# A change to a kernel

A Trainium2 kernel in raw Bass. Each change is traced through the code before it is run; then its result is given, and at the end why.

## The inputs

From the reference program:

~~~python
D_MODEL = 1024
BATCH = 1
SEQ = 256
DEPTH = 1
N_META = 16
D_SSD = D_MODEL
D_CONF = D_MODEL
D_MIX = D_SSD + D_CONF
SSD_HEADDIM = 64
SSD_HEADS = D_SSD // SSD_HEADDIM
SSD_GROUPS = 4
SSD_HPG = SSD_HEADS // SSD_GROUPS
SSD_STATE = 128
SSD_CONV = 4
SSD_CHUNK = 128
D_XBC = D_SSD + 2 * SSD_GROUPS * SSD_STATE
CONF_KERNEL = 31
D_IN = D_SSD + D_XBC + SSD_HEADS + 2 * D_CONF
PEER_HEADS = 8
PEER_NKEYS = 128
PEER_EXPERTS = PEER_NKEYS * PEER_NKEYS
PEER_DKEY = 256
PEER_TOPK = 16
PEER_BLOCK = 256
EPS = 1e-5
DEPTH_2 = 2
CHUNK = 64
Q_BLOCK = 128
N_MIXERS = 3
NEG_INF = -1e30
REL_BUCKETS = 32
REL_MAX_DIST = 128
REL_HEADS = 16
D_FF = 2816
A_HEADS = 8
A_HD = 64
A_VD = 2 * A_HD
B_HEADS = 16
B_Q_RANK = 256
B_KV_RANK = 256
B_VD = 64
IDX_HEADS = 8
IDX_DIM = 64
TOPK_MAX = 256
C_Q_HEADS = 16
C_KV_HEADS = 2
C_GROUP = C_Q_HEADS // C_KV_HEADS
C_HD = 64
WINDOW = 128
WINDOW_CHUNKS = -(-WINDOW // CHUNK)
C_BEHIND = WINDOW_CHUNKS * CHUNK
_drawn_inputs = setup_inputs
def setup_inputs(seed=0):
    out = dict(first_inputs(seed))
    for name, value in second_inputs(seed + 1).items():
        if name != "x":
            out[name + "_2"] = value
    return out
def setup_inputs(seed=0):
    import zlib
    import numpy as np
    out = dict(_drawn_inputs(seed))
    spreads = {}
    factors = {'ssd_D': 2.938, 'conf_ln_b': 2.92, 'b_q_norm_2': 8.0}
    for name, (base, spread) in spreads.items():
        noise = np.random.default_rng([zlib.crc32(name.encode()), seed]).standard_normal(out[name].shape)
        drawn = base * np.exp(spread * noise) if base else spread * noise
        out[name] = __import__('jax').numpy.asarray(drawn.astype(out[name].dtype))
    for name, factor in factors.items():
        out[name] = (out[name] * factor).astype(out[name].dtype)
    return out
~~~

## The kernel

This version passes the check below. Parts that the changes do not touch are left out, as marked.

~~~python
from contextlib import ExitStack
import numpy as np
import concourse.bass as bass
from concourse import mybir
F32 = mybir.dt.float32
F32R = mybir.dt.float32r
BF16 = mybir.dt.bfloat16
U32 = mybir.dt.uint32
ALU = mybir.AluOpType
ACT = mybir.ActivationFunctionType
AX = mybir.AxisListType.X
P = 128
D = 1024
KD = D // P
SEQ = 256
META = 16
T = META + SEQ
RING = 4
FF_CHUNKS = 2816 // P
SLOT = KD * P
PARTS = 2
# ... lines 22 to 38 left out
GATED_AT = HEADS * TILE_W + 4 * T + TILE_W + 3 * REL + HEADS * P + HEADS
PHASES = [
    ("conf", 16, 8, 16, 4), ("xbc", 16, 8, 16, 4), ("z", 8, 8, 8, 4),
    ("mix_out", 16, 8, 8, 2), ("query", 16, 8, 16, 4),
    ("down", 128, 8, 128, 4), ("up", 128, 8, 0, 4),
    ("ffn1_in", 44, 8, 44, 4), ("ffn1_out", 24, 8, 8, 4),
    ("a_in", 24, 8, 24, 4), ("a_out", 8, 8, 8, 4),
    ("ffn2_in", 44, 8, 44, 4), ("ffn2_out", 24, 8, 8, 4),
    ("ffn3_in", 44, 8, 44, 4), ("ffn3_out", 24, 8, 8, 4),
    ("b_in", 16, 8, 48, 4), ("b_out", 8, 8, 8, 4),
    ("ffn4_in", 44, 8, 44, 4), ("ffn4_out", 24, 8, 8, 4),
]
IN_PARTS = {_name: {"mix_out": 0, "a_out": 0, "b_out": 0, "b_in": 4}.get(_name, _units) for _name, _units, *_ in PHASES}
UNIT0, OUT0, UNITS, SPLIT0 = {}, {}, {}, {}
# ... lines 53 to 59 stand in the diff
VEC = {}
_c = 0
for _name, _n in [("norm_mix", 8), ("ssd_w", 64), ("ssd_b", 16), ("ssd_d", 8), ("ssd_norm", 8),
                  ("conf_w", 8 * CONF_TAPS), ("conf_b", 8), ("ln_g", 8), ("ln_b", 8), ("norm_ffn", 8),
                  ("norm_final", 8), ("dt_bias", 1), ("a_log", 1), ("ln_ffn1", 16), ("ln_mix", 16),
                  ("ln_ffn2", 16), ("qk", 2), ("lam", 4), ("subln", 1), ("latent", 4), ("b_q", 2)]:
    VEC[_name] = _c
    _c += _n
N_VEC = _c
CON = {}
_c = 0
for _name, _n in [("ident", P), ("mean_d", P), ("ones", P), ("mean_256", P), ("mean_64", P),
                  ("mean_128", P), ("upper", P), ("later", P), ("causal", P), ("iota", P), ("eps", 2)]:
    CON[_name] = _c
# ... lines 74 to 102 left out
def build(nc, a, out):
    h_spill = nc.dram_tensor("h_spill", (P, KD, SEQ), F32, kind="Internal").ap()
    bias_rows = nc.dram_tensor("bias_rows", (HEADS, P * REL), F32, kind="Internal").ap()
    with ExitStack() as ctx:
        def sb(name, shape, dt=F32):
            return ctx.enter_context(nc.sbuf_tensor(name, shape, dt))
        def sem(name):
            return ctx.enter_context(nc.semaphore(name))
        with nc.sbuf_tensor("router", [P, KD * T], F32) as router:
            pass
        h = sb("h", [P, KD, T])
        hw_hi = sb("hw_hi", [P, KD, T], F32R)
        hw_lo = sb("hw_lo", [P, KD, T], F32R)
        with nc.sbuf_tensor("hots", [P, KD * T], F32) as hots:
            pass
        with nc.sbuf_tensor("hid_parts", [P, 4, SEQ], F32R) as hid_parts:
            pass
# ... lines 120 to 128 stand in the diff
        top_i = sb("top_i", [P, 2, TOPK], U32)
        top_a = sb("top_a", [P, 2, TOPK], U32)
        ps = ctx.enter_context(nc.psum_tensor("ps", [P, 8, 512], F32))
        ident = con[:, CON["ident"]:CON["ident"] + P]
        def C(name, n=P):
            return con[:, CON[name]:CON[name] + n]
        def V(name, j=0, rows=P):
            return vec[0:rows, VEC[name] + j:VEC[name] + j + 1]
        eps = {EPS_1: con[:, CON["eps"]:CON["eps"] + 1], EPS_2: con[:, CON["eps"] + 1:CON["eps"] + 2]}
        class Carve:
            def __init__(self, base, size):
                self.base, self.at, self.size = base, 0, size
            def __call__(self, *shape):
                n = int(np.prod(shape))
                v = self.base[:, self.at:self.at + n]
                self.at += n
                assert self.at <= self.size, (self.at, self.size)
# ... lines 146 to 154 left out
        def at(v, i):
            if isinstance(i, int):
# ... lines 157 to 160 left out
        unit_done = sem("unit_done")
# ... lines 162 to 167 left out
        def chain(eng, step):
            count = [0]
            def link(ins):
                count[0] += 1
                ins.then_inc(step, 1)
                eng.wait_ge(step, count[0])
            return link
        NORM = {n: i for i, n in enumerate(["mix", "peer", "final", "ffn1", "a", "ffn2", "ffn3", "b", "ffn4"])}
        w_heads = sb("w_heads", [P, KD, 8])
        slot_t = sb("slot_t", [P, 3, SEQ])
        with nc.sbuf_tensor("before", [P, GATED_AT], F32):
            with nc.sbuf_tensor("gated_hi", [P, FF_CHUNKS, T], F32R) as gated_hi:
                with nc.sbuf_tensor("gated_lo", [P, FF_CHUNKS, T], F32R) as gated_lo:
                    pass
        big = sb("big", [P, P * SEQ])
# ... lines 183 to 260 left out
        sel_bf = sb("sel_bf", [P, TILE_W], BF16)
# ... lines 262 to 292 left out
            sem(n) for n in ("lat_ready", "lat_sq", "lat_stat", "lat_std", "lat_done")]
        w_turned, idx_mm, relu_done, sel_ready = [
            sem(n) for n in ("w_turned", "idx_mm", "relu_done", "sel_ready")]
        qa_sq, qa_stat, qa_std, qa_ready, vb_copied = [
            sem(n) for n in ("qa_sq", "qa_stat", "qa_std", "qa_ready", "vb_copied")]
        b_logits, b_soft_in, b_exp, b_p_ready, b_turned, b_copied, b_o_mm, b_o_ready, idx_ready = [
            sem(n) for n in ("b_logits", "b_soft_in", "b_exp", "b_p_ready", "b_turned", "b_copied", "b_o_mm", "b_o_ready", "idx_ready")]
        part_mm, score_step = sem("part_mm"), sem("score_step")
        hi_done = sem("hi_done")
        split_done = sem("split_done")
        hid_hi_done, hid_split, h_spilled, h_back, xn_raw, xn_hi, gated_raw, gated_hi_done, hwf_ready = [
            sem(n) for n in ("hid_hi_done", "hid_split", "h_spilled", "h_back", "xn_raw", "xn_hi", "gated_raw", "gated_hi_done", "hwf_ready")]
        u_stored = [sem("u_stored_0"), sem("u_stored_1")]
        def hid_sq(k):
# ... lines 307 to 321 stand in the diff
        def _(sp):
            def load_unit(name, i, s):
                w = a[name]
                m, c = w.shape[2], w.shape[3]
                src = w[i] if isinstance(i, int) else w[bass.ds(i, 1)].rearrange("a p k c -> (a p) k c")
                sp.dma_start(ring[:, s, 0:m * c], src.rearrange("p k c -> p (k c)")).then_inc(slot_loaded[s], 16)
            def stream(name, first=0, last=None):
# ... lines 329 to 335 stand in the diff
            sp.dma_start(vec[:, :], a["vec"]).then_inc(vec_loaded, 16)
            sp.dma_start(con[:, :], a["con"]).then_inc(con_loaded, 16)
            sp.dma_start(w_heads[:, :, :].rearrange("p k c -> p (k c)"), a["w_heads"]).then_inc(con_loaded, 16)
            sp.dma_start(w_dt.rearrange("p k c -> p (k c)"), a["w_dt"]).then_inc(wdt_loaded, 16)
            for s in range(RING):
                load_unit("conf", s, s)
            stream("conf", 1)
            for name in ("xbc", "z", "mix_out"):
                stream(name)
            sp.wait_ge(hw_ready, 8 * NORM["peer"] + 8)
            sp.dma_start(keys_t.rearrange("p k c -> p (k c)"), a["keys"]).then_inc(keys_loaded, 16)
            sp.wait_ge(acc_free, OUT0["mix_out"] + KD)
            sp.dma_start(h_spill, h[:, :, META:T]).then_inc(h_spilled, 16)
            stream("query")
            stream("down")
            stream("up", 0, 1)
            sp.wait_ge(route_turned, 1)
            sp.wait_ge(h_spilled, 16)
            sp.dma_start(h[:, :, META:T], h_spill).then_inc(h_back, 16)
            sp.dma_start(h[:, :, 0:META], a["meta_2"]).then_inc(meta_loaded, 16)
            stream("up", 1)
            sp.wait_ge(y_acc, 1)
            sp.dma_start(mask[:, 0, :], a["mask"]).then_inc(rel_loaded, 16)
            sp.dma_start(onehot[0:BUCKETS, 0, :], a["onehot"]).then_inc(rel_loaded, 16)
            sp.dma_start(rel_w[0:BUCKETS, 0, :], a["rel"]).then_inc(rel_loaded, 16)
            stream("ffn1_in")
            stream("ffn1_out")
            for name in ("a_in", "a_out", "ffn2_in", "ffn2_out", "ffn3_in", "ffn3_out"):
                stream(name)
# ... lines 365 to 371 stand in the diff
            sp.wait_ge(acc_free, OUT0["ffn4_out"] + KD)
            sp.dma_start(out, h[:, :, META:T]).then_inc(stored, 16)
            sp.wait_ge(stored, 16)
        @block.tensor
        def _(pe):
            def acc_bank(b, n):
                return ps[:, b, 0:n]
            def whole(u_it, s, bank_out, rhs, k0=0, start=True, stop=True):
                pe.wait_ge(slot_loaded[s], u_it * 16)
# ... lines 381 to 394 stand in the diff
            def stats(norm, c0, matrix="mean_d"):
                n = NORM[norm]
                for k in range(KD):
                    pe.wait_ge(sq_ready, 8 * n + k + 1)
                    last = nc.tensor.matmul(ps[:, 4, c0:T], C(matrix), sq[:, k, c0:T], start=k == 0, stop=k == KD - 1)
                last.then_inc(stat_ready, 1)
            def bank_wait(name, i, banks):
                o = OUT0[name] + i
                if o >= 4:
                    pe.wait_ge(acc_free, o - banks + 1 if i >= banks else o - 3 if name in ("xbc", "z") else OUT0[name])
# ... lines 405 to 426 stand in the diff
                pe.wait_ge(acc_free, o0)
                with pe.Fori(0, UNITS[name] // RING) as it:
                    for s in range(RING):
                        if s % 2 == 0:
                            pe.wait_ge(acc_free, it * 2 + (o0 + s // 2 - 1))
                        whole(it + (u0 // RING + 1), s, acc_bank(s // 2, n), rhs, k0=KD * (s % 2),
                              start=s % 2 == 0, stop=s % 2 == 1)
            pe.wait_ge(con_loaded, 32)
            stats("mix", 0)
            pe.wait_ge(hwf_ready, 8)
            pe.wait_ge(wdt_loaded, 16)
            for k in range(KD):
                last = nc.tensor.matmul(ps[0:HEADS, 5, 0:T], w_dt[:, k, :], hw_mix[:, k, :], start=k == 0, stop=k == KD - 1)
# ... lines 440 to 528 left out
            for e in range(KD):
                straight("z", e, normed(META), SEQ, banks=2)
# ... lines 531 to 565 left out
            for t in range(2):
                for b in range(4):
                    i = 4 * t + b
                    pe.wait_ge(acc_free, OUT0["query"] + (16 if t else 4 * b + 4))
# ... lines 570 to 576 left out
            loop_8("down", normed(META), SEQ)
# ... lines 578 to 586 left out
                    pe.wait_ge(gated_hid, n - 1)
                for i in range(4):
                    last = nc.tensor.matmul(ps[:, 6 + b, i * P:(i + 1) * P], hot_b[:, 4 * b + i, :],
                                            hot_a[:, 4 * b + i, :], start=True, stop=True)
                last.then_inc(gates_mm, 1)
            gates(0, 0, True)
            gates(1, 1, True)
            with pe.Fori(1, SEQ // 8) as it:
                gates(it * 2, 0, False)
                gates(it * 2 + 1, 1, False)
            pe.wait_ge(acc_free, OUT0["ffn1_in"])
            pe.wait_ge(gated_hid, SEQ // 4)
            for b in range(4):
                nc.tensor.matmul(ps[:, b, :], zeros, bc(zeros, 1, 4), start=True, stop=False, skip_group_check=True)
# ... lines 601 to 612 stand in the diff
                last = nc.tensor.matmul(ps[:, b, :], zeros, bc(zeros, 1, 4), start=False, stop=True, skip_group_check=True)
            last.then_inc(y_acc, 1)
            stats("final", META)
            pe.wait_ge(cols_ready, 1)
            for hd in range(HEADS):
                for half in range(2):
                    if hd >= 1:
                        pe.wait_ge(u_copied, hd)
                    last = nc.tensor.matmul(ps[:, 5 + half, 0:REL // 2], bias_cols[0:BUCKETS, hd, :],
                                            onehot[0:BUCKETS, 0, half * (REL // 2):(half + 1) * (REL // 2)],
                                            start=True, stop=True)
                last.then_inc(u_mm, 1)
            def ffn(f, c0):
                n = NORM[f"ffn{f}"]
# ... lines 627 to 646 left out
            for half in range(2):
                for c, (t0, n) in enumerate(CHUNKS):
                    i = 3 * half + c
                    pe.wait_ge(acc_free, OUT0["a_in"] + 16 + 4 * half + 4)
# ... lines 651 to 655 left out
            def a_logits(i):
# ... lines 657 to 659 left out
                if i == 0:
                    pe.wait_ge(qk_ready, 16)
                    pe.wait_ge(acc_free, OUT0["a_out"])
# ... lines 663 to 704 left out
            for e in range(KD):
                bank_wait("a_out", e, 4)
                u = UNIT0["a_out"] + e
                whole(u // RING + 1, u % RING, acc_bank(e % 4, T), lambda k: o_a[:, k, :])
            ffn(2, 0)
            ffn(3, 0)
            stats("b", 0)
            pe.wait_ge(hw_ready, 8 * NORM["b"])
            for e in range(4):
                straight("b_in", e, normed(0), T)
            u, o = UNIT0["b_in"] + 4, OUT0["b_in"] + 4
            pe.wait_ge(acc_free, o - 3)
            pe.wait_ge(slot_loaded[u % RING], (u // RING + 1) * 16)
            parts = (hw_hi[:, :, :].bitcast(F32), hw_lo[:, :, :].bitcast(F32))
            for k in range(KD):
                for i, x in enumerate(parts):
                    nc.tensor.matmul(ps[:, 0, 0:T], ring[:, u % RING, k * P:(k + 1) * P], x[:, k, :], start=k + i == 0, stop=k + i == KD)
            pe.wait_ge(acc_free, o - 2)
# ... lines 723 to 729 stand in the diff
                    pe.wait_ge(lat_std, 1)
                for k in range(2):
                    last = nc.tensor.matmul(ps[:, 4, 0:T], C("mean_256"), sq[:, 2 * i + k, :], start=k == 0, stop=k == 1)
                last.then_inc(lat_stat, 1)
            pe.wait_ge(lat_sq, 5)
            pe.wait_ge(lat_std, 2)
            nc.tensor.matmul(ps[:, 4, 0:T], C("mean_64"), sq[:, 4, :], start=True, stop=True).then_inc(lat_stat, 1)
            pe.wait_ge(acc_free, OUT0["b_in"] + 6)
            for t in range(2):
                last = nc.tensor.transpose(ps[:, 5, t * 8:(t + 1) * 8], w_idx[0:8, 0, t * P:(t + 1) * P], ident[0:8, 0:8])
            last.then_inc(w_turned, 1)
            pe.wait_ge(lat_done, 2)
            def up_q(j):
                u = UNIT0["b_in"] + 5 + j
                pe.wait_ge(slot_loaded[u % RING], (u // RING + 1) * 16)
                for b in range(4):
                    o = OUT0["b_in"] + 6 + 4 * j + b
                    pe.wait_ge(acc_free, o - 3)
                    for k in range(2):
                        c0 = (2 * b + k) * P
                        last = nc.tensor.matmul(ps[:, (b + 2) % 4, 0:SEQ], ring[:, u % RING, c0:c0 + P], lat[:, k, META:T],
# ... lines 751 to 757 stand in the diff
            for i in range(8):
                p0 = 64 * (i % 2)
                if i >= 2:
                    pe.wait_ge(relu_done, i - 1)
                q, k = q_idx[p0:p0 + 64, i // 2, :], k_idx[p0:p0 + 64, 0, :]
                b = 6 + i % 2
                nc.tensor.matmul(ps[:, b, 0:TILE_1], q[:, 0:P], k[:, 0:TILE_1], start=True, stop=True)
                nc.tensor.matmul(ps[:, b, TILE_1:TILE_W], q[:, P:SEQ], k, start=True, stop=True).then_inc(idx_mm, 1)
            def q_stat(hd):
                pe.wait_ge(qa_sq, 2 * hd + 2)
                if hd >= 1:
                    pe.wait_ge(qa_std, hd)
                else:
                    pe.wait_ge(lat_std, 3)
# ... lines 772 to 774 left out
            for j in range(1, 10):
                if j < 9:
                    up_q(j)
                if j >= 2:
                    q_stat(2 * (j - 2))
                    q_stat(2 * (j - 2) + 1)
            u = UNIT0["b_in"] + 14
            for k in range(2):
                pe.wait_ge(slot_loaded[(u + k) % RING], ((u + k) // RING + 1) * 16)
            for c, (t0, n) in enumerate(CHUNKS):
                for half in range(2):
                    o = OUT0["b_in"] + 42 + 2 * c + half
                    pe.wait_ge(acc_free, o - 3)
                    for k in range(2):
# ... lines 789 to 795 stand in the diff
                if hd == 0:
                    pe.wait_ge(sel_ready, 1)
                    pe.wait_ge(qa_ready, 2 * HEADS)
                    pe.wait_ge(acc_free, OUT0["b_out"])
                if hd >= 4:
                    pe.wait_ge(b_soft_in, hd - 3)
                b = hd % 4
                for t, (c0, n) in enumerate(((0, TILE_1), (TILE_1, T))):
                    for k in range(2):
                        nc.tensor.matmul(ps[:, b, c0:c0 + n], q_abs[:, 2 * hd + k, t * P:(t + 1) * P], lat[:, 2 + k, 0:n],
                                         start=k == 0, stop=False)
                    last = nc.tensor.matmul(ps[:, b, c0:c0 + n], ident_bf[:, :], sel_bf[:, c0:c0 + n], start=False, stop=True)
                last.then_inc(b_logits, 1)
            def b_value(hd):
# ... lines 810 to 812 left out
                else:
                    pe.wait_ge(acc_free, OUT0["b_out"])
# ... lines 815 to 829 left out
                nc.tensor.matmul(o[:, P:SEQ], v_b[:, 2, e], pb_1[:, hd % 2, SEQ:SEQ + P], start=False, stop=True).then_inc(b_o_mm, 1)
            b_logit(0)
            for hd in range(1, HEADS):
                b_logit(hd)
                b_value(hd - 1)
            b_value(HEADS - 1)
            pe.wait_ge(b_o_ready, KD)
            for e in range(KD):
                bank_wait("b_out", e, 4)
                u = UNIT0["b_out"] + e
                whole(u // RING + 1, u % RING, acc_bank(e % 4, SEQ), lambda k: o_b[:, k, :])
            ffn(4, META)
        @block.vector
        def _(dve):
# ... lines 844 to 853 stand in the diff
                dve.wait_ge(std_ready, n + 1)
                V_.reciprocal(rstd[:, c0:T], std[:, c0:T]).then_inc(rstd_ready, 1)
                dve.wait_ge(rstd_ready, n + 1)
            def gain(base, k, c0):
                g = vec[:, base + k:base + k + 1]
                link(V_.tensor_scalar(hw_hi[:, k, c0:T], h[:, k, c0:T], g, None, ALU.mult))
                V_.scalar_tensor_tensor(hw_lo[:, k, c0:T], h[:, k, c0:T], g, hw_hi[:, k, c0:T].bitcast(F32),
                                        ALU.mult, ALU.subtract).then_inc(hw_ready, 1)
# ... lines 862 to 873 stand in the diff
            def add_three(name, base, c0):
# ... lines 875 to 881 stand in the diff
                        low(name, e + 2)
                    if e % 3 == 2 and base is not None:
                        dve.wait_ge(acc_free, OUT0[name] + j + 1)
                        gain(base, j, c0)
            def add_single(name, base, c0):
                for j in range(KD):
                    V_.tensor_tensor(h[:, j, c0:T], result(name, j, T - c0), h[:, j, c0:T], ALU.add).then_inc(acc_free, 1)
                    dve.wait_ge(acc_free, OUT0[name] + j + 1)
                    gain(base, j, c0)
            dve.wait_ge(h_loaded, 32)
            dve.wait_ge(vec_loaded, 16)
            for k in range(KD):
                V_.tensor_scalar(hw_mix[:, k, :], h[:, k, :], V("norm_mix", k), None, ALU.mult).then_inc(hwf_ready, 1)
# ... lines 895 to 916 left out
            def conv_taps(task):
                j, part = task // 4, task % 4
                if part == 0:
                    link(V_.tensor_scalar(conf[:, j, :], glu[:, j, META:META + SEQ], V("conf_w", j * CONF_TAPS),
                                          V("conf_b", j), ALU.mult, ALU.add))
                for k in range(max(1, 8 * part), min(CONF_TAPS, 8 * part + 8)):
# ... lines 923 to 937 left out
            def xbc_event(i):
                s = i % 4
                V_.tensor_tensor(raw[:, s, SSD_TAPS - 1:], result("xbc", i, T), rstd[:, :], ALU.mult).then_inc(acc_free, 1)
                dve.wait_ge(acc_free, OUT0["xbc"] + i + 1)
# ... lines 942 to 1082 left out
            def step(ins):
                link(ins)
                results[0] += 1
                if results[0] % 7 == 0:
                    low("down", ahead[0])
# ... lines 1088 to 1110 left out
            while ahead[0] % RING != 2:
                low("down", ahead[0])
                ahead[0] += 1
            with dve.Fori(ahead[0] // RING, UNITS["down"] // RING) as it:
                for s in range(RING):
                    low("down", s + 2, it)
# ... lines 1117 to 1125 left out
            def column(row, tok):
                if isinstance(tok, int):
# ... lines 1128 to 1135 left out
            def gate_hidden(n, tok, b):
                dve.wait_ge(gates_mm, n + 1)
                v = (hid[:, :, tok:tok + 4] if isinstance(tok, int) else hid[:, :, bass.ds(tok, 4)]).rearrange("p i t -> p t i")
                V_.tensor_tensor(v, v, ps[:, 6 + b, :].rearrange("p (t i) -> p t i", t=4), ALU.mult).then_inc(gated_hid, 1)
            one_hots(0, 0)
            dve.wait_ge(acc_free, OUT0["up"])
# ... lines 1142 to 1150 left out
            def hidden_low(it, c):
                dve.wait_ge(hid_hi_done, it * 4 + (c + 1))
                b = c % PARTS
# ... lines 1154 to 1157 left out
            with dve.Fori(0, UNITS["up"] // RING - 1) as it:
                for s in range(RING):
                    low("up", s + 2, it)
                    hidden_low(it, s + 2)
            for s in range(UNITS["up"] - RING, UNITS["up"]):
                low("up", s + 2)
                if s + 2 < UNITS["up"]:
# ... lines 1165 to 1167 left out
            for j in range(KD):
                V_.tensor_tensor(h[:, j, META:T], ps[:, j // 2, (j % 2) * SEQ:(j % 2 + 1) * SEQ], h[:, j, META:T],
                                 ALU.add).then_inc(h_ready, 1)
            invert("final", META)
            dve.wait_ge(meta_loaded, 16)
            for j in range(KD):
                V_.scalar_tensor_tensor(h[:, j, META:T], h[:, j, META:T], V("norm_final", j), rstd[:, META:T],
                                        ALU.mult, ALU.mult).then_inc(h_ready, 1)
            dve.wait_ge(rel_loaded, 48)
            V_.tensor_copy(bias_cols[0:BUCKETS, :, :], bc(rel_w[0:BUCKETS, 0, :], 2, P)).then_inc(cols_ready, 1)
            dve.wait_ge(h_ready, 16)
            for k in range(KD):
                gain(VEC["ln_ffn1"], k, 0)
            def ffn(f, c0, base):
# ... lines 1182 to 1192 stand in the diff
                        if s % 2:
                            n = g0 + p + 1
                            dve.wait_ge(acc_free, it * 4 + (OUT0[name] + s + 1))
                            dve.wait_ge(silu_ready, it * 2 + n)
                            V_.tensor_tensor(up_a[:, p, c0:T], up_a[:, p, c0:T], up_b[:, p, c0:T],
                                             ALU.mult).then_inc(gated_raw, 1)
                            dve.wait_ge(gated_raw, it * 2 + n)
                            hi = at(gated_hi, it * 2 + p)[:, c0:T]
                            V_.tensor_copy(hi, up_a[:, p, c0:T]).then_inc(gated_hi_done, 1)
                            dve.wait_ge(gated_hi_done, it * 2 + n)
                            V_.tensor_tensor(at(gated_lo, it * 2 + p)[:, c0:T], up_a[:, p, c0:T], hi.bitcast(F32),
                                             ALU.subtract).then_inc(gated_ready, 1)
                add_three(f"ffn{f}_out", base, c0)
            ffn(1, 0, VEC["ln_mix"])
# ... lines 1207 to 1216 left out
            for e in range(16):
# ... lines 1218 to 1220 left out
                if e == 0:
                    dve.wait_ge(acc_free, OUT0["a_in"] + 16)
# ... lines 1223 to 1273 left out
            copy_o(7)
            for i in range(KD):
                dve.wait_ge(o_std, i + 1)
                link(V_.reciprocal(q_a[:, i, :], q_a[:, i, :]))
                if i == 0:
                    dve.wait_ge(o_copied, 8)
                V_.scalar_tensor_tensor(o_a[:, i, :], o_a[:, i, :], sm[:, 5:6], q_a[:, i, :], ALU.mult, ALU.mult).then_inc(o_ready, 1)
            add_single("a_out", VEC["ln_ffn2"], 0)
            first_lows("ffn2_in")
            ffn(2, 0, VEC["ln_ffn1"] + KD)
            ffn(3, 0, VEC["ln_mix"] + KD)
            invert("b", 0)
            o0 = OUT0["b_in"]
            for e in range(4):
# ... lines 1288 to 1294 stand in the diff
            link(V_.tensor_scalar(g_b[:, 0, :], vec[:, VEC["b_q"]:VEC["b_q"] + 2], 1 / 16, None, ALU.mult))
            for i, (r, parts) in enumerate(((relu[:, 0, 0:T], (0, 1)), (relu[:, 1, 0:T], (2, 3)))):
                dve.wait_ge(lat_std, i + 1)
                link(V_.reciprocal(r, r))
                if i == 0:
                    dve.wait_ge(acc_free, o0 + 6)
                for k in parts:
                    V_.scalar_tensor_tensor(lat[:, k, :], lat[:, k, :], V("latent", k), r, ALU.mult, ALU.mult).then_inc(lat_done, 1)
            dve.wait_ge(lat_std, 3)
            link(V_.reciprocal(sel[:, 0, 0:T], sel[:, 0, 0:T]))
            V_.tensor_tensor(k_idx[:, 0, :], k_idx[:, 0, :], sel[:, 0, 0:T], ALU.mult).then_inc(lat_done, 1)
            dve.wait_ge(w_turned, 1)
            link(V_.tensor_copy(w_tok.rearrange("p t n -> p (t n)"), ps[:, 5, 0:16]))
            def query_result(j, b):
# ... lines 1309 to 1315 stand in the diff
                query_result(0, b)
            TILES = ((0, TILE_1), (TILE_1, TILE_W))
            for i in range(8):
                dve.wait_ge(relu_done, i + 1)
                for t, (a0, a1) in enumerate(TILES):
                    if i == 0:
                        ins = V_.tensor_scalar(sel[:, 0, a0:a1], relu[:, 0, a0:a1], w_tok[:, t, 0:1], None, ALU.mult)
                    else:
                        ins = V_.scalar_tensor_tensor(sel[:, 0, a0:a1], relu[:, i % 2, a0:a1], w_tok[:, t, i:i + 1],
                                                      sel[:, 0, a0:a1], ALU.mult, ALU.add)
                ins.then_inc(score_step, 1)
                dve.wait_ge(score_step, i + 1)
            def norm_heads(hd):
                dve.wait_ge(qa_std, hd + 1)
                r = soft_b[:, hd % 2, 0:SEQ]
                link(V_.reciprocal(r, r))
                for k in range(2):
                    x = q_abs[:, 2 * hd + k, :]
                    V_.scalar_tensor_tensor(x, x, g_b[:, 0, k:k + 1], r, ALU.mult, ALU.mult).then_inc(qa_ready, 1)
            for j in range(1, 9):
                for b in range(4):
                    query_result(j, b)
                if j >= 2:
                    norm_heads(2 * (j - 2))
                    norm_heads(2 * (j - 2) + 1)
            norm_heads(14)
            norm_heads(15)
            for c, (t0, n) in enumerate(CHUNKS):
                for half in range(2):
                    i = 2 * c + half
# ... lines 1346 to 1352 stand in the diff
                for t, (a0, a1) in enumerate(TILES):
                    link(V_.max(top8[:, 0, 8 * t:8 * t + 8], sel[:, 0, a0:a1]))
                for t, (a0, a1) in enumerate(TILES):
                    link(V_.match_replace(sel[:, 0, a0:a1], top8[:, 0, 8 * t:8 * t + 8], sel[:, 0, a0:a1], TAKEN))
            V_.tensor_scalar(sel_bf[:, :], sel[:, 0, :], TAKEN / 2, NEG, ALU.is_gt, ALU.mult).then_inc(sel_ready, 1)
            sb_ = small_b[:, 0, :]
            def b_start(hd):
                dve.wait_ge(b_logits, hd + 1)
                if hd >= 2:
                    dve.wait_ge(b_turned, 2 * (hd - 1))
                c = 8 * (hd % 2)
                for t, (a0, a1) in enumerate(TILES):
                    ins = V_.tensor_tensor_reduce(soft_b[:, hd % 2, a0:a1], ps[:, hd % 4, a0:a1], bias[:, hd, a0:a1],
                                                  1.0, TAKEN, ALU.add, ALU.max, sb_[:, c + t:c + t + 1])
# ... lines 1367 to 1391 left out
        def _(act):
# ... lines 1393 to 1417 left out
            def conf_sigmoid(j):
                act.wait_ge(acc_free, OUT0["conf"] + 2 * j + 2)
# ... lines 1420 to 1440 left out
            def z_silu(e):
                act.wait_ge(acc_free, OUT0["z"] + e + 1)
# ... lines 1443 to 1449 left out
            for e in range(8):
# ... lines 1451 to 1453 left out
                if e < 2:
                    n = CHUNKS[e][1]
                    act.wait_ge(turned, 3 * e + 3)
                    A_(b_tok[0:n, e, :], ps[0:n, 7, :], ACT.Copy).then_inc(btok_done, 1)
# ... lines 1458 to 1474 left out
                act.wait_ge(ln_in, k + 1)
                A_(mix[:, KD + k, :], conf[:, k, :], ACT.Silu, bias=V("ln_b", k), scale=V("ln_g", k)).then_inc(mix_ready, 1)
            high("query", 0)
            high("query", 1)
            squares("peer", META, acc_free, OUT0["mix_out"])
            root("peer", META, EPS_1)
            for e in range(16):
                high("query", e + 2)
            for i in range(8):
                t, b = i // 4, i % 4
                act.wait_ge(s_mm, i + 1)
                A_(scores[:, t, 4 * b:4 * b + 4, :].rearrange("p j k -> p (j k)"), ps[:, 5 + i % 2, :], ACT.Copy).then_inc(s_done, 1)
            def hidden(first, last):
# ... lines 1488 to 1494 stand in the diff
            g = gate.rearrange("p t k -> p (t k)")
            A_(g, g, ACT.Exp).then_inc(gate_exp, 1)
# ... lines 1497 to 1503 stand in the diff
            hidden_high(0, 1)
            with act.Fori(0, UNITS["up"] // RING - 1) as it:
                for s in range(RING):
                    high("up", s + 2, it)
                    hidden_high(it, s + 2)
            for s in range(UNITS["up"] - RING, UNITS["up"]):
                high("up", s + 2)
                if s + 2 < UNITS["up"]:
                    hidden_high(0, s + 2)
            squares("final", META, h_ready, 0)
            root("final", META, EPS_1)
            for hd in range(HEADS):
                act.wait_ge(u_mm, hd + 1)
                if hd >= 2:
                    act.wait_ge(u_stored[hd % 2], 16 * (hd // 2))
                A_(u_rows[:, hd % 2, 0:REL // 2], ps[:, 5, 0:REL // 2], ACT.Copy)
                A_(u_rows[:, hd % 2, REL // 2:REL], ps[:, 6, 0:REL // 2], ACT.Copy).then_inc(u_copied, 1)
# ... lines 1521 to 1528 left out
            def ffn(f, c0):
                root(f"ffn{f}", c0, EPS_2)
                o0 = OUT0[f"ffn{f}_in"]
                with act.Fori(0, FF_CHUNKS // 2) as it:
                    for s in range(RING):
                        high(f"ffn{f}_in", s + 2, it)
                        if s % 2 == 0:
                            p = s // 2
                            act.wait_ge(acc_free, it * 4 + (o0 + 2 * p + 1))
                            A_(up_a[:, p, c0:T], up_a[:, p, c0:T], ACT.Silu).then_inc(silu_ready, 1)
                name = f"ffn{f}_out"
                for e in range(UNITS[name]):
                    if f < 4 or e + 2 < UNITS[name]:
                        high(name, e + 2)
                    if e % 3 == 2 and f < 4:
                        j = e // 3
                        act.wait_ge(acc_free, OUT0[name] + j + 1)
# ... lines 1546 to 1548 left out
            for e in range(8):
                high("a_in", e + 2)
                act.wait_ge(acc_free, OUT0["a_in"] + e + 1)
# ... lines 1552 to 1554 left out
            for i in range(8, 24):
# ... lines 1556 to 1560 left out
                if i < 16:
                    act.wait_ge(acc_free, OUT0["a_in"] + i + 1)
# ... lines 1563 to 1567 left out
            for half in range(2):
                for c, (t0, n) in enumerate(CHUNKS):
                    i = 3 * half + c
                    act.wait_ge(v_turned, i + 1)
                    A_(v_tok[0:n, c, half * 512:(half + 1) * 512], ps[0:n, 5 + i % 2, :], ACT.Copy).then_inc(v_copied, 1)
# ... lines 1573 to 1581 left out
            def a_copy(hd):
                act.wait_ge(p_turned, 2 * hd + 1)
                A_(p_t0[0:META, hd % 2, :], ps[0:META, 4, 0:T], ACT.Copy).then_inc(p_copied, 1)
                act.wait_ge(p_turned, 2 * hd + 2)
                A_(p_t1[:, hd % 2, :], ps[:, 5, 0:SEQ + P], ACT.Copy).then_inc(p_copied, 1)
# ... lines 1587 to 1600 left out
            squares("ffn2", 0, acc_free, OUT0["a_out"])
# ... lines 1602 to 1604 left out
            for e in range(5):
                if e + 2 < IN_PARTS["b_in"]:
                    high("b_in", e + 2)
                act.wait_ge(acc_free, OUT0["b_in"] + e + 1)
# ... lines 1609 to 1622 left out
            for j in range(1, 10):
                if j < 9:
                    for b in range(4):
                        act.wait_ge(acc_free, OUT0["b_in"] + 6 + 4 * j + b + 1)
# ... lines 1627 to 1640 left out
            def b_copy(hd):
                act.wait_ge(b_turned, 2 * hd + 1)
                A_(pb_0[0:META, hd % 2, :], ps[0:META, 4, 0:SEQ], ACT.Copy).then_inc(b_copied, 1)
                act.wait_ge(b_turned, 2 * hd + 2)
                A_(pb_1[:, hd % 2, :], ps[:, 5, 0:SEQ + P], ACT.Copy).then_inc(b_copied, 1)
# ... lines 1646 to 1652 left out
            squares("ffn4", META, acc_free, OUT0["b_out"])
# ... lines 1654 to 1696 left out
def layout(i):
# ... lines 1698 to 1712 left out
    a["down"] = f["peer_w_down"][0].reshape(P, P, KD, P).transpose(0, 3, 2, 1)
    a["up"] = f["peer_w_up"][0].reshape(P, P, KD, P)
# ... lines 1715 to 1753 left out
~~~

## The check

Each version is built for the chip and then run in the instruction-level simulator with its race detector on. The run must end, and the outputs must be finite and agree with the reference within bounds. A version can fail by a data race, a semaphore race, a deadlock, NaN or inf, wrong values, a read of memory that it has not written, or a refusal by the build. The simulator fills memory that was never written with NaN and refuses most reads of bytes that still belong to an earlier tile. The race detector takes semaphore waits and drains, with what follows from them, as order. Queue order serves between TensorE's matmuls and transposes, except in the row-tile case below; on another engine it does not order a compute instruction's write after an earlier compute instruction's read, whatever the distance. It also counts as data races, when nothing orders them, two engines on one PSUM bank and 32-partition quadrant, reads included; two matmuls from different row tiles of one tiling mode into one bank and quadrant; and two Pool instructions in which different Q7 cores both read or both write the same 16 partitions, the cores being counted from each operand's start partition. A wait on an engine's compute instruction covers its earlier compute instructions. Most reads of SBUF or PSUM bytes last written under another tensor's name are refused, padding included.

## Change 1, to the kernel above

~~~diff
--- before.py
+++ after.py
@@ -53,7 +53,7 @@
 _u = _o = _v = 0
 for _name, _units, _m, _outs, _nb in PHASES:
     UNIT0[_name], OUT0[_name], UNITS[_name], SPLIT0[_name] = _u, _o, _units, _v
-    assert _u % RING == 0 and _v % PARTS == 0
+    assert _u % RING == 0
     _u += _units
     _o += _outs
     _v += IN_PARTS[_name]
@@ -120,9 +120,10 @@
         sq = sb("sq", [P, KD, T])
         rstd = sb("rstd", [P, T])
         std = sb("std", [P, T])
+        with nc.sbuf_tensor("ring_lo", [P, RING, SLOT], F32R) as ring_lo:
+            pass
         ring = sb("ring", [P, RING, SLOT])
-        w_hi = sb("w_hi", [P, PARTS, SLOT], F32R)
-        w_lo = sb("w_lo", [P, PARTS, SLOT], F32R)
+        w_hi = sb("w_hi", [P, RING, SLOT], F32R)
         con = sb("con", [P, N_CON])
         vec = sb("vec", [P, N_VEC])
         ident_bf = sb("ident_bf", [P, P], BF16)
@@ -307,15 +308,13 @@
             return glu[:, k, 0:SEQ]
         block = ctx.enter_context(nc.Block())
         def part_high(eng, name, it, c):
-            u, v = UNIT0[name] + c, SPLIT0[name] + c
+            u = UNIT0[name] + c
             eng.wait_ge(slot_loaded[u % RING], (it + (u // RING + 1)) * 16)
-            if not (isinstance(it, int) and it * 4 + v < PARTS):
-                eng.wait_ge(unit_done, it * 4 + (v - 1))
-            nc.scalar.activation(w_hi[:, v % PARTS, :], ring[:, u % RING, :], ACT.Copy).then_inc(hi_done, 1)
+            nc.scalar.activation(w_hi[:, u % RING, :], ring[:, u % RING, :], ACT.Copy).then_inc(hi_done, 1)
         def part_low(eng, name, it, c):
             u, v = UNIT0[name] + c, SPLIT0[name] + c
             eng.wait_ge(hi_done, it * 4 + (v + 1))
-            eng.tensor_tensor(w_lo[:, v % PARTS, :], ring[:, u % RING, :], w_hi[:, v % PARTS, :].bitcast(F32),
+            eng.tensor_tensor(ring_lo[:, u % RING, :], ring[:, u % RING, :], w_hi[:, u % RING, :].bitcast(F32),
                               ALU.subtract).then_inc(split_done, 1)
         CHUNKS = [(0, META), (META, P), (META + P, P)]
         @block.sync
@@ -329,7 +328,7 @@
                 u0, n = UNIT0[name], UNITS[name]
                 with sp.Fori(first, last or n // RING) as it:
                     for s in range(RING):
-                        sp.wait_ge(split_done, it * RING + (u0 + s - RING + 1))
+                        sp.wait_ge(unit_done, it * RING + (u0 + s - RING + 1))
                         load_unit(name, it * RING + s, s)
             sp.dma_start(h[:, :, META:T], a["x"]).then_inc(h_loaded, 16)
             sp.dma_start(h[:, :, 0:META], a["meta"]).then_inc(h_loaded, 16)
@@ -365,7 +364,7 @@
             for i, (part, n) in enumerate([(p, k) for p, n in (("b_lat", 4), ("b_idx", 1), ("b_uq", 9), ("b_uv", 2))
                                            for k in range(n)]):
                 u = UNIT0["b_in"] + i
-                sp.wait_ge(split_done, u - RING + 1)
+                sp.wait_ge(unit_done, u - RING + 1)
                 load_unit(part, n, u % RING)
             for name in ("b_out", "ffn4_in", "ffn4_out"):
                 stream(name)
@@ -381,14 +380,14 @@
                 for k in range(KD):
                     last = nc.tensor.matmul(bank_out, ring[:, s, k * P:(k + 1) * P], rhs(k0 + k),
                                             start=start and k == 0, stop=stop and k == KD - 1)
-                last.then_inc(split_done, 1)
+                last.then_inc(unit_done, 1)
             def split(units, b, bank_out, hi, lo, m=KD, k0=0, start=True, stop=True):
                 pe.wait_ge(split_done, units)
                 for k in range(m):
                     w = slice(k * P, (k + 1) * P)
                     nc.tensor.matmul(bank_out, w_hi[:, b, w], hi(k0 + k), start=start and k == 0, stop=False)
                     nc.tensor.matmul(bank_out, w_hi[:, b, w], lo(k0 + k), start=False, stop=False)
-                    last = nc.tensor.matmul(bank_out, w_lo[:, b, w], hi(k0 + k), start=False, stop=stop and k == m - 1)
+                    last = nc.tensor.matmul(bank_out, ring_lo[:, b, w], hi(k0 + k), start=False, stop=stop and k == m - 1)
                 last.then_inc(unit_done, 1)
             def normed(c0, c1=T):
                 return lambda k: hw_hi[:, k, c0:c1], lambda k: hw_lo[:, k, c0:c1]
@@ -405,22 +404,22 @@
             def straight(name, i, parts, n, banks=4):
                 bank_wait(name, i, banks)
                 u = UNIT0[name] + i
-                split(u + 1, u % PARTS, acc_bank(i % banks, n), *parts)
+                split(SPLIT0[name] + i + 1, u % RING, acc_bank(i % banks, n), *parts)
             def loop_8(name, parts, n):
-                u0, o0 = UNIT0[name], OUT0[name]
+                u0, o0 = SPLIT0[name], OUT0[name]
                 pe.wait_ge(acc_free, o0)
                 with pe.Fori(0, UNITS[name] // RING) as it:
                     for s in range(RING):
                         pe.wait_ge(acc_free, it * 4 + (o0 + s - 3))
-                        split(it * 4 + (u0 + s + 1), s % PARTS, acc_bank(s, n), *parts)
+                        split(it * 4 + (u0 + s + 1), s, acc_bank(s, n), *parts)
             def loop_3(name, parts, n):
-                u0, o0 = UNIT0[name], OUT0[name]
+                u0, o0 = SPLIT0[name], OUT0[name]
                 pe.wait_ge(acc_free, o0)
                 with pe.Fori(0, UNITS[name] // 12) as it:
                     for s in range(12):
                         if s % 3 == 0:
                             pe.wait_ge(acc_free, it * 4 + (o0 + s // 3 - 3))
-                        split(it * 12 + (u0 + s + 1), s % PARTS, acc_bank(s // 3, n), *parts,
+                        split(it * 12 + (u0 + s + 1), s % RING, acc_bank(s // 3, n), *parts,
                               m=(KD, KD, FF_CHUNKS - 2 * KD)[s % 3], k0=KD * (s % 3), start=s % 3 == 0, stop=s % 3 == 2)
             def loop_pair(name, rhs, n):
                 u0, o0 = UNIT0[name], OUT0[name]
@@ -601,12 +600,12 @@
             with pe.Fori(0, UNITS["up"] // RING) as it:
                 for s in range(RING):
                     b = s % PARTS
-                    pe.wait_ge(split_done, it * 4 + (UNIT0["up"] + s + 1))
+                    pe.wait_ge(split_done, it * 4 + (SPLIT0["up"] + s + 1))
                     pe.wait_ge(hid_split, it * 4 + (s + 1))
                     for j in range(KD):
                         w = slice(j * P, (j + 1) * P)
-                        for weight, part in ((w_hi, b), (w_hi, 2 + b), (w_lo, b)):
-                            last = nc.tensor.matmul(ps[:, j // 2, (j % 2) * SEQ:(j % 2 + 1) * SEQ], weight[:, b, w],
+                        for weight, part in ((w_hi, b), (w_hi, 2 + b), (ring_lo, b)):
+                            last = nc.tensor.matmul(ps[:, j // 2, (j % 2) * SEQ:(j % 2 + 1) * SEQ], weight[:, s, w],
                                                     hid_parts[:, part, :], start=False, stop=False, skip_group_check=True)
                     last.then_inc(unit_done, 1)
             for b in range(4):
@@ -723,7 +722,7 @@
             for k in range(KD):
                 for i, x in enumerate(parts):
                     last = nc.tensor.matmul(ps[0:8, 1, 0:SEQ], w_heads[:, k, :], x[:, k, META:T], start=k + i == 0, stop=k + i == KD)
-            last.then_inc(split_done, 1)
+            last.then_inc(unit_done, 1)
             for i in range(2):
                 pe.wait_ge(lat_sq, 2 * i + 2)
                 if i:
@@ -751,7 +750,7 @@
                                                 start=k == 0, stop=k == 1)
                     if b < 3:
                         last.then_inc(part_mm, 1)
-                last.then_inc(split_done, 1)
+                last.then_inc(unit_done, 1)
             up_q(0)
             pe.wait_ge(lat_done, 5)
             pe.wait_ge(acc_free, OUT0["b_in"] + 10)
@@ -789,7 +788,7 @@
                         last = nc.tensor.matmul(ps[0:n, (2 + 2 * c + half) % 4, :], lat[:, 2 + k, t0:t0 + n],
                                                 ring[:, (u + k) % RING, half * 512:(half + 1) * 512], start=k == 0, stop=k == 1)
                     if (c, half) == (2, 1):
-                        last.then_inc(split_done, 2)
+                        last.then_inc(unit_done, 2)
                     else:
                         last.then_inc(part_mm, 1)
             def b_logit(hd):
@@ -844,10 +843,7 @@
             link = chain(dve, dve_step)
             V_ = nc.vector
             def result(name, i, n, banks=4):
-                if IN_PARTS[name] > i:
-                    dve.wait_ge(unit_done, SPLIT0[name] + i + 1)
-                else:
-                    dve.wait_ge(split_done, UNIT0[name] + i + 1)
+                dve.wait_ge(unit_done, UNIT0[name] + i + 1)
                 return ps[:, i % banks, 0:n]
             def invert(norm, c0):
                 n = NORM[norm]
@@ -862,12 +858,11 @@
             def low(name, c, it=0):
                 part_low(V_, name, it, c)
             def first_lows(name):
-                dve.wait_ge(split_done, UNIT0[name])
                 low(name, 0)
                 low(name, 1)
             def add_pair(name, base, c0):
                 for j in range(KD):
-                    dve.wait_ge(split_done, UNIT0[name] + 2 * j + 2)
+                    dve.wait_ge(unit_done, UNIT0[name] + 2 * j + 2)
                     V_.tensor_tensor(h[:, j, c0:T], ps[:, j % 2, 0:T - c0], h[:, j, c0:T], ALU.add).then_inc(acc_free, 1)
                     dve.wait_ge(acc_free, OUT0[name] + j + 1)
                     gain(base, j, c0)
@@ -875,7 +870,7 @@
                 for e in range(UNITS[name]):
                     j = e // 3
                     if e % 3 == 2:
-                        dve.wait_ge(unit_done, SPLIT0[name] + e + 1)
+                        dve.wait_ge(unit_done, UNIT0[name] + e + 1)
                         V_.scalar_tensor_tensor(h[:, j, c0:T], ps[:, j % 4, 0:T - c0], 0.5, h[:, j, c0:T],
                                                 ALU.mult, ALU.add).then_inc(acc_free, 1)
                     if base is not None or e + 2 < UNITS[name]:
@@ -1182,11 +1177,11 @@
                 g0 = FF_CHUNKS * (f - 1)
                 invert(f"ffn{f}", c0)
                 name = f"ffn{f}_in"
-                v0 = SPLIT0[name]
+                u0 = UNIT0[name]
                 with dve.Fori(0, FF_CHUNKS // 2) as it:
                     for s in range(RING):
                         p = s // 2
-                        dve.wait_ge(unit_done, it * 4 + (v0 + s + 1))
+                        dve.wait_ge(unit_done, it * 4 + (u0 + s + 1))
                         V_.tensor_tensor((up_a, up_b)[s % 2][:, p, c0:T], ps[:, s, 0:T - c0], rstd[:, c0:T],
                                          ALU.mult).then_inc(acc_free, 1)
                         low(name, s + 2, it)
@@ -1288,7 +1283,7 @@
                 V_.tensor_tensor(lat[:, e, :], result("b_in", e, T), rstd[:, :], ALU.mult).then_inc(acc_free, 1)
                 if e + 2 < IN_PARTS["b_in"]:
                     low("b_in", e + 2)
-            dve.wait_ge(split_done, UNIT0["b_in"] + 5)
+            dve.wait_ge(unit_done, UNIT0["b_in"] + 5)
             V_.tensor_tensor(k_idx[:, 0, :], ps[:, 0, 0:T], rstd[:, :], ALU.mult).then_inc(acc_free, 1)
             V_.scalar_tensor_tensor(w_idx[0:8, 0, :], ps[0:8, 1, 0:SEQ], 8.0 ** -0.5, rstd[0:8, META:T],
                                     ALU.mult, ALU.mult).then_inc(acc_free, 1)
@@ -1309,7 +1304,7 @@
                 if b < 3:
                     dve.wait_ge(part_mm, 3 * j + b + 1)
                 else:
-                    dve.wait_ge(split_done, UNIT0["b_in"] + 6 + j)
+                    dve.wait_ge(unit_done, UNIT0["b_in"] + 6 + j)
                 dst = q_idx[:, b, :] if j == 0 else q_abs[:, 4 * (j - 1) + b, :]
                 V_.tensor_copy(dst, ps[:, (b + 2) % 4, 0:SEQ]).then_inc(acc_free, 1)
             for b in range(4):
@@ -1346,7 +1341,7 @@
                     if i < 5:
                         dve.wait_ge(part_mm, 27 + i + 1)
                     else:
-                        dve.wait_ge(split_done, UNIT0["b_in"] + 16)
+                        dve.wait_ge(unit_done, UNIT0["b_in"] + 16)
                     V_.tensor_copy(v_b[0:n, c, half * 512:(half + 1) * 512], ps[0:n, (2 + i) % 4, :]).then_inc(acc_free, 1)
             link(V_.tensor_tensor(sel[:, 0, :], sel[:, 0, :], mask[:, 0, :], ALU.add))
             for r in range(DSA_ROUNDS):
@@ -1488,7 +1483,7 @@
                 with act.Fori(first, last) as it:
                     for s in range(RING):
                         high("down", s + 2, it)
-                        act.wait_ge(unit_done, it * RING + (SPLIT0["down"] + s + 1))
+                        act.wait_ge(unit_done, it * RING + (UNIT0["down"] + s + 1))
                         A_(at(hid, it * RING + s), ps[:, s, 0:SEQ], ACT.Gelu).then_inc(acc_free, 1)
             hidden(0, SAFE)
             act.wait_ge(gate_in, 1)
@@ -1497,7 +1492,7 @@
             hidden(SAFE, P // RING)
             def hidden_high(it, c):
                 if not (isinstance(it, int) and it * 4 + c < PARTS):
-                    act.wait_ge(unit_done, it * 4 + (SPLIT0["up"] + c - 1))
+                    act.wait_ge(unit_done, it * 4 + (UNIT0["up"] + c - 1))
                 A_(hid_parts[:, c % PARTS, :], at(hid, it * 4 + c), ACT.Copy).then_inc(hid_hi_done, 1)
             act.wait_ge(gated_hid, SEQ // 4)
             hidden_high(0, 0)
~~~

### Trace

1. Hunks in diff order:
   - The assert loses `_v % PARTS == 0`.
   - `ring_lo` (F32R, [P,4,SLOT]) is opened and closed just before `ring`. `w_hi` grows from 2 to 4 slots and `w_lo` goes.
   - `part_high` indexes `u % RING` and drops its `unit_done` wait. `part_low` writes `ring_lo[:, u % RING]`.
   - SP streams, and the b_in loads, wait on `unit_done`, not `split_done`.
   - `whole`, the b_idx unit, `up_q` and the last b_uv matmul increment `unit_done`. `split` reads `ring_lo`.
   - `straight`, `loop_8`, `loop_3` and the up loop take split counts from `SPLIT0` and slots from RING.
   - DVE `result`, `first_lows`, `add_pair`, `add_three`, `ffn`, b_in, `query_result` and the b_uv copy change waits.
   - ACT `hidden` and `hidden_high` use `UNIT0`.

2. Space and addresses. A slot is 8·128·4 = 4096 bytes per partition. Old `w_hi` + `w_lo` took 2+2 slots = 16384 bytes, and new `w_hi` takes 4 slots = 16384 bytes. `ring_lo` is released before `ring` is taken and has the same 16384 bytes, so it lies exactly over `ring`, slot for slot. The total does not grow.

3. Is the in-place split sound? `eng.tensor_tensor(ring_lo[:, s], ring[:, s], w_hi[:, s].bitcast(F32), ALU.subtract)` reads and writes the same address element by element, fp32 in and 4-byte out. A two-source fp32 op runs at 1×, by the Trainium skill's page on VectorE perf modes, so no second port is writing half a pattern ahead. Both inputs start at partition 0. Output position equals input position, so nothing is overwritten before it is read.

4. Names of the bytes. The DMA writes under `ring`; ACT reads `ring` for the high part; the engine given to `part_low` reads `ring` and then writes `ring_lo`; PE reads `ring_lo`. The next DMA writes `ring` again. A trap would be a partial load: `load_unit` fills only `0:m*c`, while `part_high` reads the whole slot, so a short unit would leave old `ring_lo` bytes in the tail. Each streamed array has one `m, c` for all its units. ffn_out's first unit of a triple uses m = KD = 8, so its array must be 8·128 wide, even for the triple's last unit that uses 6. `down` and `up` are (…, KD, P). `up_q` uses 8 blocks of 128 and b_uv uses 2·512, both 1024. The slots are filled whole.

5. Count of `unit_done`. All increments come from PE, in unit order: `split` one, `whole` one, the up loop one. For b_in: 4 from `straight`, 1 for idx, 9 from `up_q` (j = 0..8), 2 from the final b_uv matmul, giving 16, which equals UNITS. So `unit_done == UNIT0 + i + 1` after unit i. The first five bases are conf 0, xbc 16, z 32, mix_out 40, query 56, then down 72, up 200, ffn1_in 328.

6. Count of `split_done`. Now only `part_low` increments it. SPLIT0: conf 0, xbc 16, z 32, mix_out 40, query 40, down 56, up 184. PE for query unit 0 waits `SPLIT0 + 0 + 1` = 41; the low of query 0 has v = 40 and is the 41st. `up` s = 0, it = 0 waits 185, met by v = 184. For b_in, lows 0..3 only, and b_out adds 0, so ffn4_in starts at b_in's SPLIT0 + 4, matching `IN_PARTS`. PE no longer increments `split_done`; with that the `split_done` wait in `first_lows` has no job left.

7. Slot indices. `_u % RING == 0` is still asserted. `loop_8` uses s = u % 4. `loop_3` uses `s % RING` with 12 units a trip, a multiple of 4. The up loop uses s for weights and b = s % 2 for `hid_parts`. `SPLIT0` parity no longer selects a buffer, so the lost assert protects nothing.

8. Does dropping the wait in `part_high` expose `w_hi`? Take u = 20 (xbc 4), slot 0. SP waits `unit_done` ≥ 17, meaning unit 16 is finished, then loads; ACT waits `slot_loaded[0]` ≥ (0+6)·16 = 96, that load. PE's reads of `w_hi[0]` for unit 16 precede it through the DMA. The low part's read of `w_hi[0]` precedes PE's `split_done` wait. For conf 0..3 there is no earlier user. The Fori form adds `it` to both sides.

9. Can the DMA overwrite a slot in use? Load of u follows unit u-4. For a split unit PE waited on its low, which waited `hi_done`, so ACT's read and the low's read and write are all before. For a whole unit PE itself is the only reader. In conf's stream, it = 1, s = 0 waits 1+0: 4+0-4+1 = 1. The last trip of up, it = 31, s = 3: 124+200+0 = 324 = unit 323 done, loading 327. Correct.

10. Can `slot_loaded` run past a waiter? Load u+4 starts only after unit u is finished, after every wait on load u.

11. Deadlock. High and low run two units ahead. Load e+2 needs PE unit e-2, whose low was issued earlier. Where the units before it are split units too, the old high of split unit v already needed unit v-2 done, so the new need of u-4 is weaker there. SP now blocks on PE rather than on lows: `stream("up", 0, 1)` needs down's units 124..127 computed before `h_back` is issued. PE's last down units need bank releases by ACT's gelu loop, which waits `gate_in`. The `gate_in` producer is not printed, but `h_back` refills h for additions after `y_acc`, and the keys were loaded earlier.

12. Boundary up → ffn1_in. Highs and lows 128 and 129 need loads that SP issues after `y_acc`. On ACT, `hidden_high` 126 and 127 come at s = 124, 125, before high 128 at s = 126; DVE's visible order also puts low 128 after low 127. PE needs neither 128 nor 129 to finish up and raise `y_acc`. No cycle.

13. Boundaries with whole units. ffn2_in unit 0 loads after a_out unit 4, which needs no ffn2_in low; DVE calls `first_lows("ffn2_in")` after `add_single("a_out")`. b_uv's double increment delays b_out units 2 and 3 until `v_b` matmuls are issued and done, and those units are not needed earlier.

14. Result waits. `add_pair` j = 0 waits 40+2 = 42, both mix_out units. `add_three` waits `UNIT0 + e + 1`. `ffn` waits `it*4 + u0 + s + 1`. Gelu waits 72+s+1. `hidden_high` c = 2 waits 200+1 = 201, up unit 0 finished, which frees `hid_parts` 0; `hidden_low` follows through `hid_hi_done`. b_idx waits UNIT0+5, `query_result` UNIT0+6+j, last b_uv UNIT0+16. All name the right unit.

15. Operand rules. `ring_lo` is F32R, written by `part_low` with the rounding that `w_lo` had, and paired with F32R moving parts. Values are unchanged. Unprinted uses of these two semaphores cannot be checked.

16. Weighing. No fault follows from the printed lines. The riskiest new access is `part_low`'s write of `ring_lo` over `ring`; it is closed behind by `eng.wait_ge(hi_done, ...)` and ahead by `sp.wait_ge(unit_done, it * RING + (u0 + s - RING + 1))`. The forecast is a pass.

Verdict before the run: it passes the check (chance of passing: 88 in 100).

### Result

The version passed the check.

## Why change 1 passed

A near version failed with a data race:

~~~text
RaceCondition: Single-core race (core 0)
READ(ring_lo) without proper synchronization with prior op WRITE(ring) that updates slot_loaded_0 to 832, but this READ only waited on slot_loaded_0 >= 816. The prior op is SDMA packets on HWDGE queue of SP (qSPDynamicHW) engines 0,1,2,3,4,5,6,7,8,9,10,11,12,13,14,15 (#214 on engine 0).
Prior Instruction I-379 :  SP DMACopy out=[dt.float32@ring_set:[[4096, 128], [1, 1024]], R64[SP_bcreg0_lo:SP_bcreg0_hi]] in=[dt.float32@in_up_dram_set:R[SP_tmp_377][[1024, 128], [1, 1024]], R64[SP_bcreg0_lo:SP_bcreg0_hi]] queue=qSPDynamicHW mode=Copy oob_is_err=True cce_op=AluOpType.bypass single_packet=False ant_dge_precooked=True  update:S[slot_loaded_0]+=16
[cut]
~~~

From that version to this one:

~~~diff
--- before.py
+++ after.py
@@ -606,5 +606,5 @@
                         w = slice(j * P, (j + 1) * P)
                         for weight, part in ((w_hi, b), (w_hi, 2 + b), (ring_lo, b)):
-                            last = nc.tensor.matmul(ps[:, j // 2, (j % 2) * SEQ:(j % 2 + 1) * SEQ], weight[:, b, w],
+                            last = nc.tensor.matmul(ps[:, j // 2, (j % 2) * SEQ:(j % 2 + 1) * SEQ], weight[:, s, w],
                                                     hid_parts[:, part, :], start=False, stop=False, skip_group_check=True)
                     last.then_inc(unit_done, 1)
~~~

The change most easily breaks where the split parts move from two buffers to the four `ring` slots, in the `up` loop. That loop has two indices: `b = s % PARTS` still selects `hid_parts`, while the weights must follow the slot. `weight[:, s, w]` does this, since `part_low` writes `ring_lo[:, u % RING, :]` and `UNIT0["up"]` = 200 is a multiple of 4.

The near version reads `weight[:, b, w]`. At s = 2 that is slot 0, not slot 2. PE's order for slot 0 comes only from unit 200's load: 16·(200/4 + 1) = 816, the message's value. SP reloads slot 0 for unit 204, raising `slot_loaded_0` to 832, after `unit_done` reaches 4 + (200 + 0 − 4 + 1) = 201. That proves unit 200 finished, but not unit 202, which likely made the reported read. The race names both `ring_lo` and `ring`, confirming that they share bytes.

With `s`, unit 202 reads slot 2, and its reload for unit 206 waits for 203, so unit 202 is done. The rule comes from the code: a slot is released by its own unit's `unit_done`, so no later unit may still read that load. In the kernel before the change, `w_hi[:, b, w]` was right because `w_hi` had two slots. The near version would probably also multiply by another unit's weights; that value was not run.

On a chip. No chip run of this version is shown, and a pass in the simulator leaves that open.

The trace in hindsight. The forecast was right. Step 7 decided it ("The up loop uses s for weights and b = s % 2 for `hid_parts`"), with step 9 giving the release rule, although step 16 put the main risk in the overlay of `ring_lo` on `ring`. Step 4's widths outside `down` and `up` rest on left-out layout lines, step 11 leaves the `gate_in` producer unprinted, and step 12 leaves part of the DVE tail unprinted. The pass settles these doubts for the simulator only.

To carry over. When split buffers go from two slots to the load ring's four, check each reader's index separately from the index of the other operand in the same loop, and check that the count releasing a slot belongs to the last unit that reads it.
